# A change to a kernel

A Trainium2 kernel in Tile. Each change is traced through the code before it is run; then its result is given, and at the end why.

## The inputs

From the reference program:

~~~python
D_MODEL = 1024
BATCH = 1
SEQ = 512
DEPTH = 1
CHUNK = 64
CONV_WIDTH = 31
CONV_DIM = D_MODEL
RWKV_DIM = D_MODEL
RWKV_HEAD = 64
RWKV_HEADS = RWKV_DIM // RWKV_HEAD
DECAY_LORA = 64
AAA_LORA = 64
GATE_LORA = 128
D_FF = 4 * D_MODEL
N_BRANCH = 2
RMS_EPS = 1e-6
LN_EPS = 1e-5
GN_EPS = 64e-5
RWKV_COLS = 3 * RWKV_DIM + DECAY_LORA + AAA_LORA + GATE_LORA
IN_COLS = 2 * CONV_DIM + RWKV_COLS + N_BRANCH * D_MODEL
kernel_name = 'hybrid_conformer_rwkv7_adaln_block'
_first_inputs = setup_inputs
_narrow_inputs = setup_inputs
~~~

The reference program's inputs, by name, type and shape:

~~~text
x: float32 [1, 512, 1024]
c: float32 [1, 1024]
w_ada: float32 [1, 1024, 6144]
b_ada: float32 [1, 6144]
g_norm1: float32 [1, 1024]
w_in: float32 [1, 1024, 7424]
conv_w: float32 [1, 31, 1024]
conv_b: float32 [1, 1024]
conv_ln_g: float32 [1, 1024]
conv_ln_b: float32 [1, 1024]
w_conv_pw: float32 [1, 1024, 1024]
b_conv_pw: float32 [1, 1024]
rwkv_mix: float32 [1, 3328]
rwkv_w0: float32 [1, 1024]
rwkv_w2: float32 [1, 64, 1024]
rwkv_a0: float32 [1, 1024]
rwkv_a2: float32 [1, 64, 1024]
rwkv_g2: float32 [1, 128, 1024]
rwkv_k_k: float32 [1, 1024]
rwkv_k_a: float32 [1, 1024]
rwkv_r_k: float32 [1, 16, 64]
rwkv_gn_g: float32 [1, 1024]
rwkv_gn_b: float32 [1, 1024]
w_rwkv_o: float32 [1, 1024, 1024]
w_out: float32 [1, 1024, 1024]
g_norm2: float32 [1, 1024]
w_ff1: float32 [1, 1024, 4096]
w_ff2: float32 [1, 4096, 1024]
g_final: float32 [1024]
~~~

## The kernel

This version passes the check below.

~~~python
from contextlib import ExitStack
import concourse.bass as bass
import concourse.tile as tile
from concourse import mybir
from concourse._compat import with_exitstack
F32 = mybir.dt.float32
F32R = mybir.dt.float32r
AF = mybir.ActivationFunctionType
ALU = mybir.AluOpType
AX = mybir.AxisListType
PSUM = bass.MemoryType.PSUM
P = 128
T = 512
D = 1024
KC = 8
C = 64
NCH = 8
TAPS = 31
PAD = TAPS - 1
KAPPA = 0.6065306597126334
VEC = {}
_n = 0
for _name, _w in (
    ("c", 8), ("b_ada", 48), ("g_norm1", 8), ("conv_b", 8), ("ln_g", 8), ("ln_b", 8), ("b_pw", 8),
    ("mix", 26), ("w0", 8), ("a0", 8), ("k_k", 8), ("k_a", 8), ("r_k", 8), ("gn_g", 8), ("gn_b", 8),
    ("g_norm2", 8), ("g_final", 8), ("conv_w", 8 * TAPS),
):
    VEC[_name] = (_n, _w)
    _n += _w
NVEC = _n
CST = {}
_n = 0
for _name, _w in (("e4", 512), ("ident", 128), ("gmask", 128), ("blk", 128), ("blk32", 32)):
    CST[_name] = (_n, _w)
    _n += _w
NCST = _n
@with_exitstack
def tile_block(ctx: ExitStack, tc: tile.TileContext, xT, vec, cst, x0, w_ada, w_in, w2a2, g2w,
               w_pw, w_o, w_out, w_ff1, w_ff2, out, dbg=None):
    nc = tc.nc
    sb = ctx.enter_context(tc.tile_pool(name="sb", bufs=1))
    pools = {}
    ps = ctx.enter_context(tc.tile_pool(name="ps", bufs=1, space=PSUM))
    dve, act, pool, pe = nc.vector, nc.scalar, nc.gpsimd, nc.tensor
    cnt = [0]
    def nm(s):
        cnt[0] += 1
        return f"{s}{cnt[0]}"
    A2 = {"BK", "Pt", "s4", "X", "tm", "TT", "kk", "co", "w2t"}
    def t2k(shape=(P, T), dt=F32, tag="t2k", bufs=9):
        home = sb if tag == "t2k" else pools["A2" if tag in A2 else "A"]
        return home.tile(list(shape), dt, name=nm(tag), tag=tag, bufs=bufs)
    def b8(dt=F32, shape=(P, 4, T)):
        return sb.tile(list(shape), dt, name=nm("b8"), tag="b8", bufs=4)
    def g8(dt=F32, shape=(P, 4, T)):
        return pools["B"].tile(list(shape), dt, name=nm("g8"), tag="g8", bufs=8)
    def psum(tag, bufs, shape=(P, T)):
        return ps.tile(list(shape), F32, name=nm(tag), tag=tag, bufs=bufs)
    def pmisc(shape=(P, T)):
        return psum("misc", 2, shape)
    vt = sb.tile([P, NVEC], F32, name="vt")
    ct = sb.tile([P, NCST], F32, name="ct")
    def V(name, j=0, w=1):
        o = VEC[name][0] + j
        return vt[:, o:o + w]
    def K(name):
        o, w = CST[name]
        return ct[:, o:o + w]
    ident, gmask, blk, blk32 = (K(n) for n in ("ident", "gmask", "blk", "blk32"))
    ones = sb.tile([P, P], F32, name="ones")
    pool.memset(ones, 1.0)
    cmask = sb.tile([P, T], F32, name="cmask")
    pool.memset(cmask, 1.0)
    pool.memset(cmask.rearrange("p (c t) -> p c t", t=C)[:, :, 0:1], 0.0)
    e4 = K("e4").rearrange("p (q c) -> p q c", c=P)
    cols = sb.tile([P, 136], F32, name="cols")
    ada = cols[:, 0:48]
    mix1 = cols[:, 48:74]
    ka1 = cols[:, 74:82]
    G1 = cols[:, 82:90]
    G2 = cols[:, 90:98]
    eps = cols[:, 98:101]
    csil = cols[:, 104:112]
    for i, e in enumerate((1e-6, 1e-5, 64e-5)):
        pool.memset(eps[:, i:i + 1], e)
    def ada_sum(m, half, pieces, alloc, by_pe=()):
        c0 = m * D + half * 512
        acc = sb.tile([P, 512], F32, name=nm("asum"), tag="asum", bufs=2)
        kc, first, rest = 0, True, []
        for n in pieces:
            wa = alloc(n)
            nc.sync.dma_start(wa, w_ada[kc * P:(kc + n) * P, c0:c0 + 512].rearrange("(k p) c -> p k c", p=P))
            for i in range(n):
                if kc in by_pe:
                    rest.append((wa[:, i, :], csil[:, kc:kc + 1]))
                elif first:
                    dve.tensor_scalar(acc, wa[:, i, :], csil[:, kc:kc + 1], None, ALU.mult)
                    first = False
                else:
                    dve.scalar_tensor_tensor(acc, wa[:, i, :], csil[:, kc:kc + 1], acc, ALU.mult, ALU.add)
                kc += 1
        return rest + [(acc, ones[:, 0:1])]
    def ada_col(m, sums):
        pc = psum("conv", 1, (P, 8))
        for half in range(2):
            for j in range(4):
                o = pc[:, half * 4 + j:half * 4 + j + 1]
                for i, (w, col) in enumerate(sums[half]):
                    pe.matmul(o, w[:, j * P:(j + 1) * P], col, start=i == 0, stop=i == len(sums[half]) - 1)
        dve.tensor_tensor(ada[:, m * 8:m * 8 + 8], pc, V("b_ada", m * 8, 8), ALU.add)
    def ada_part(m, pieces, alloc):
        ada_col(m, [ada_sum(m, half, pieces, alloc) for half in range(2)])
    def rms_sum(src, ssum, kc, eng):
        if kc == 0:
            act.activation(ssum, src, AF.Square)
        else:
            sq = sb.tile([P, T], F32, name=nm("nsq"), tag="nsq", bufs=2)
            act.activation(sq, src, AF.Square)
            eng.tensor_tensor(ssum, ssum, sq, ALU.add)
    def bcast_rows(dst, rows):
        for q in range(4):
            pe.matmul(dst[:, q * P:(q + 1) * P], e4[:, q, :], rows, start=True, stop=True)
    def rms_finish(ssum, ei, ps_alloc=pmisc):
        pq = ps_alloc((P, P))
        ssum = ssum if isinstance(ssum, list) else [ssum]
        for q in range(4):
            for i, sm in enumerate(ssum):
                pe.matmul(pq[32 * q:32 * q + 32, :], ones[:, 0:32], sm[:, q * P:(q + 1) * P], start=i == 0,
                          stop=i == len(ssum) - 1, tile_position=(0, 32 * q))
        rt = sb.tile([P, P], F32, name=nm("nrm"), tag="nrm", bufs=1)
        act.activation(rt, pq, AF.Sqrt, scale=1.0 / D, bias=eps[:, ei:ei + 1])
        dve.reciprocal(rt, rt)
        pr = ps_alloc((P, T))
        bcast_rows(pr, rt)
        return pr
    def pair(al=None):
        t = [(al or b8)(F32R) for _ in range(2)]
        return lambda kc: t[kc // 4][:, kc % 4, :]
    last, last_low = [None], [None]
    def wload(src, r0, c0, keep=None, eng=None):
        raw = (keep or sb).tile([P, KC, P], F32, name=nm("raw"), tag="kraw" if keep else "raw", bufs=4 if keep else 2)
        nc.sync.dma_start(raw, src[r0:r0 + D, c0:c0 + P].rearrange("(k p) c -> p k c", p=P))
        wH = sb.tile([P, KC, P], F32R, name=nm("wH"), tag="wH", bufs=2)
        wL = sb.tile([P, KC, P], F32R, name=nm("wL"), tag="wL", bufs=2)
        act.copy(wH, raw)
        i = (eng or pool).tensor_tensor(wL, raw, wH, ALU.subtract)
        if not eng:
            last_low[0] = i
        return wH, wL, raw
    def wmul(w, aH, aL):
        wH, wL, raw = w
        acc = psum("mm", 2)
        for kc in range(KC):
            pe.matmul(acc, wH[:, kc, :], aH(kc), start=kc == 0, stop=False)
            pe.matmul(acc, wH[:, kc, :], aL(kc), start=False, stop=False)
            last[0] = pe.matmul(acc, wL[:, kc, :], aH(kc), start=False, stop=kc == KC - 1)
        return acc
    def dense(src, r0, c0, aH, aL):
        return wmul(wload(src, r0, c0), aH, aL)
    def after_dense():
        return tc.issue_after(last[0].ins)
    def shift_col(dst, raw, col):
        with tc.issue_after(last_low[0].ins):
            pool.tensor_tensor(raw, raw, col.unsqueeze(2).to_broadcast([P, KC, P]), ALU.mult)
        red = t2k((P, P))
        dve.reduce_sum(red, raw.rearrange("p k c -> p c k"), AX.X)
        with after_dense():
            pe.matmul(dst, red, ones[:, 0:1], start=True, stop=True)
    def w_in_block(c0):
        return dense(w_in, 0, c0, hH, hL)
    def shifted(acc, dst, j):
        act.activation(dst, acc, AF.Copy, scale=mix1[:, j:j + 1])
        dve.scalar_tensor_tensor(dst[:, 1:T], acc[:, 0:T - 1], V("mix", j), dst[:, 1:T], ALU.mult, ALU.add)
    st0 = ExitStack()
    start = st0.enter_context(tc.tile_pool(name="start", bufs=1))
    nc.sync.dma_start(vt, vec)
    xt = [start.tile([P, 4, T], F32, name=nm("xb"), tag="xb", bufs=2) for i in range(2)]
    for i in range(4):
        nc.sync.dma_start(xt[i // 2][:, i % 2 * 2:i % 2 * 2 + 2, :], xT[i * 256:(i + 1) * 256].rearrange("(k p) t -> p k t", p=P))
    act.activation(csil, V("c", 0, 8), AF.Silu)
    x0f = lambda kc: xt[kc // 4][:, kc % 4, :]
    wan = lambda n: start.tile([P, n, 512], F32, name=nm("wa"), tag="wa", bufs=4)
    ssum = t2k()
    for kc in range(KC):
        rms_sum(x0f(kc), ssum, kc, dve)
    a0 = ada_sum(1, 0, (4, 4), wan, (5,))
    nc.sync.dma_start(ct[:, 0:512], cst[:, 0:512])
    pr = rms_finish(ssum, 0)
    rs = t2k()
    act.copy(rs, pr)
    for kc in range(KC):
        pool.tensor_tensor(x0f(kc), x0f(kc), rs, ALU.mult)
    a1 = ada_sum(1, 1, (4, 2, 2), wan, ())
    ada_col(1, [a0, a1])
    dve.scalar_tensor_tensor(G1, ada[:, 8:16], 1.0, V("g_norm1", 0, 8), ALU.add, ALU.mult)
    early = [D, 0, D + P, P]
    ew = [wload(w_in, 0, c0, start, eng) for c0, eng in zip(early[:2], (dve, pool))]
    gal = lambda dt: start.tile([P, 4, T], dt, name=nm("g8"), tag="g8", bufs=4)
    gH, gL = pair(gal), pair(gal)
    for kc in range(KC):
        act.activation(gH(kc), x0f(kc), AF.Copy, scale=G1[:, kc:kc + 1])
        dve.scalar_tensor_tensor(gL(kc), x0f(kc), G1[:, kc:kc + 1], gH(kc), ALU.mult, ALU.subtract)
    dve.tensor_scalar(mix1, V("mix", 0, 26), -1.0, 1.0, ALU.mult, ALU.add)
    dve.tensor_scalar(ka1, V("k_a", 0, 8), -1.0, 1.0, ALU.mult, ALU.add)
    eacc = []
    def early_mul(i):
        ea = start.tile([P, T], F32, name=nm("ea"), tag="ea", bufs=4)
        act.copy(ea, wmul(ew[i], gH, gL))
        eacc.append(ea)
    early_mul(0)
    early_mul(1)
    ew += [wload(w_in, 0, c0, start) for c0 in early[2:]]
    ada_part(0, (4, 4), wan)
    early_mul(2)
    early_mul(3)
    nc.sync.dma_start(ct[:, 512:], cst[:, 512:])
    hH, hL = pair(), pair()
    for kc in range(KC):
        t = t2k()
        dve.tensor_scalar(t, x0f(kc), G1[:, kc:kc + 1], ada[:, kc:kc + 1], ALU.mult, ALU.add)
        act.copy(hH(kc), t)
        dve.tensor_tensor(hL(kc), t, hH(kc), ALU.subtract)
    R0 = 2 * D
    xwa = sb.tile([P, T], F32, name="xwa")
    sgx = sb.tile([P, T], F32, name="sgx")
    shifted(w_in_block(R0 + 3 * D), xwa, 24)
    act.activation(xwa[0:64, :], xwa[0:64, :], AF.Tanh)
    shifted(w_in_block(R0 + 3 * D + P), sgx, 25)
    act.activation(sgx, sgx, AF.Sigmoid)
    pcol = psum("conv", 1, (P, 4))
    for i in range(4):
        shift_col(pcol[:, i:i + 1], ew[i][2], ada[:, 0:8])
    ecol = cols[:, 112:116]
    act.copy(ecol, pcol)
    zs = {}
    for p in range(2):
        act.activation(eacc[2 * p], eacc[2 * p], AF.Sigmoid, bias=ecol[:, 2 * p:2 * p + 1])
        zs[p] = sb.tile([P, PAD + T], F32, name=nm("z"), tag="z", bufs=3)
        pool.memset(zs[p][:, 0:PAD], 0.0)
        dve.scalar_tensor_tensor(zs[p][:, PAD:], eacc[2 * p + 1], ecol[:, 2 * p + 1:2 * p + 2], eacc[2 * p], ALU.add, ALU.mult)
    st0.close()
    csum = sb.tile([P, T], F32, name="csum")
    dram = ctx.enter_context(tc.tile_pool(name="dram", bufs=1, space=bass.MemoryType.DRAM))
    conv_d = [dram.tile([P, T], F32, name=f"conv{j}", tag=f"conv{j}") for j in range(KC)]
    def conv_in(p):
        acc_b = w_in_block(D + p * P)
        sz = t2k(tag="cv", bufs=2)
        act.activation(sz, acc_b, AF.Sigmoid)
        z = sb.tile([P, PAD + T], F32, name=nm("z"), tag="z", bufs=3)
        pool.memset(z[:, 0:PAD], 0.0)
        acc_a = w_in_block(p * P)
        dve.tensor_tensor(z[:, PAD:], acc_a, sz, ALU.mult)
        return z
    def conv_taps(p, z):
        acc = psum("conv", 1)
        w = lambda j: V("conv_w", p * TAPS + j)
        act.activation(acc, z[:, 0:T], AF.Identity, scale=w(0), bias=V("conv_b", p))
        o = csum if p == 0 else t2k(tag="co", bufs=1)
        for j in range(1, TAPS):
            dve.scalar_tensor_tensor(acc if j < TAPS - 1 else o, z[:, j:j + T], w(j), acc, ALU.mult, ALU.add)
        nc.sync.dma_start(conv_d[p], o)
        if p:
            (dve if p == 7 else pool).tensor_tensor(csum, csum, o, ALU.add)
    NB = 2
    yo_d = dram.tile([D, T], F32, name="yo_d")
    def r3(ap):
        return ap.rearrange("p (c t) -> p c t", t=C)
    def atile(tag, shape, bufs=1):
        return pools["A2" if tag in A2 else "A"].tile(list(shape), F32, name=nm(tag), tag=tag, bufs=bufs)
    class Grp:
        pass
    def group_k(g):
        G = Grp()
        blocks = [g * NB + b for b in range(NB)]
        G.k, G.a, G.sg, G.vb = [], [], [], []
        pss = pmisc((P, NB, P))
        for b, p in enumerate(blocks):
            k = t2k(tag="kk", bufs=2)
            shifted(w_in_block(R0 + D + p * P), k, 8 + p)
            G.k.append(k)
            w2t = pools["A2"].tile([P, P], F32, name=nm("w2t"), tag="w2t", bufs=2)
            nc.sync.dma_start(w2t, w2a2[:, p * P:(p + 1) * P])
            with after_dense():
                pw = pmisc()
                pe.matmul(pw, w2t[0:64, :], xwa[0:64, :], start=True, stop=True)
                pa = pmisc()
                pe.matmul(pa, w2t[64:128, :], xwa[64:128, :], start=True, stop=True)
            sg = t2k()
            act.activation(sg, pw, AF.Sigmoid, bias=V("w0", p))
            a = t2k()
            act.activation(a, pa, AF.Sigmoid, bias=V("a0", p))
            G.sg.append(sg)
            G.a.append(a)
        for b, p in enumerate(blocks):
            sq = t2k()
            act.activation(sq, G.k[b], AF.Square, scale=V("k_k", p))
            with after_dense():
                for q in range(4):
                    pe.matmul(pss[32 * q:32 * q + 32, b, :], blk32, sq[:, q * P:(q + 1) * P], start=True, stop=True,
                              tile_position=(0, 32 * q))
        rn = t2k((P, NB, P), tag="rn", bufs=1)
        G.sqrt = act.activation(rn, pss, AF.Sqrt)
        dve.tensor_scalar(rn, rn, 1e-12, None, ALU.max)
        dve.reciprocal(rn, rn)
        G.rn = rn
        return G
    def group_prep(g, G):
        blocks = [g * NB + b for b in range(NB)]
        G.AR = atile("AR", (P, NB, NCH, 2 * C))
        G.UV = atile("UV", (P, NB, NCH, 2, C))
        G.bkT = atile("bkT", (P, NB, NCH, 2, C))
        G.G = atile("G", (P, NB, 2, NCH, P))
        G.PC = atile("PC", (P, NB, NCH), 2)
        Pts, Pis, BKs, kps = [], [], [], []
        for b, p in enumerate(blocks):
            cum = G.sg[b]
            dve.tensor_tensor_scan(cum, cmask, cum, 0.0, ALU.mult, ALU.add)
            Pt = atile("Pt", (P, NCH, C + 1), 2)
            pool.memset(Pt[:, :, 0:1], 1.0)
            with tc.issue_after(G.sqrt.ins):
                act.activation(Pt[:, :, 1:], r3(cum), AF.Exp, scale=-KAPPA)
            pool.tensor_copy(G.PC[:, b, :], Pt[:, :, C])
            Pi = t2k()
            with tc.issue_after(G.sqrt.ins):
                act.activation(Pi, cum, AF.Exp, scale=KAPPA)
            Pts.append(Pt)
            Pis.append(Pi)
        def decay_k(b, p):
            k, a = G.k[b], G.a[b]
            prn = pmisc()
            with after_dense():
                bcast_rows(prn, G.rn[:, b, :])
            kkn = t2k()
            dve.scalar_tensor_tensor(kkn, k, V("k_k", p), prn, ALU.mult, ALU.mult)
            dve.scalar_tensor_tensor(G.AR[:, b, :, 0:C], r3(kkn), -1.0, Pts[b][:, :, 0:C], ALU.mult, ALU.mult)
            BK = atile("BK", (P, NCH, 3 * C), 2)
            pool.tensor_tensor(kkn, kkn, a, ALU.mult)
            dve.tensor_tensor(BK[:, :, C:2 * C], r3(kkn), r3(Pis[b]), ALU.mult)
            act.activation(a, a, AF.Identity, scale=V("k_a", p), bias=ka1[:, p:p + 1])
            kp = t2k()
            pool.tensor_tensor(kp, k, a, ALU.mult)
            dve.tensor_tensor(BK[:, :, 0:C], r3(kp), r3(Pis[b]), ALU.mult)
            act.copy(BK[64:128, :, 2 * C:3 * C], BK[64:128, :, 0:C])
            BKs.append(BK)
            kps.append(kp)
        def load_r(b, p):
            r = t2k()
            shifted(w_in_block(R0 + p * P), r, p)
            return r
        def mul_r(b, p, r):
            dve.tensor_tensor(G.AR[:, b, :, C:2 * C], r3(r), Pts[b][:, :, 1:], ALU.mult)
            dve.scalar_tensor_tensor(r, r, V("r_k", p), kps[b], ALU.mult, ALU.mult)
        def load_v(b, p):
            v = t2k()
            shifted(w_in_block(R0 + 2 * D + p * P), v, 16 + p)
            return v
        def products(b, p, r, v):
            BK = BKs[b]
            for cq in range(2):
                pt = pmisc((P, 4, 2, C))
                for i in range(4):
                    pe.transpose(pt[:, i].rearrange("p e t -> p (e t)"), BK[:, cq * 4 + i, 0:2 * C], ident)
                cs = slice(cq * 4, cq * 4 + 4)
                act.copy(G.bkT[:, b, cs, 0, :], pt[:, :, 0, :])
                act.copy(G.bkT[0:64, b, cs, 1, :], pt[64:128, :, 1, :])
                act.copy(G.bkT[64:128, b, cs, 1, :], pt[0:64, :, 1, :])
            for e in range(2):
                for cq in range(2):
                    pg = pmisc((P, 4, P))
                    for i in range(4):
                        c = cq * 4 + i
                        pe.matmul(pg[:, i, :], BK[64 * e:64 * e + 64, c, C * e:C * e + 2 * C],
                                  G.AR[64 * e:64 * e + 64, b, c, :], start=True, stop=True)
                    dve.tensor_tensor(G.G[:, b, e, cq * 4:cq * 4 + 4, :], pg,
                                      gmask.unsqueeze(1).to_broadcast([P, 4, P]), ALU.mult)
            pb = pmisc()
            pe.matmul(pb, blk, r, start=True, stop=True)
            G.vb.append(t2k(tag="vb", bufs=4))
            dve.tensor_tensor(G.vb[b], pb, v, ALU.mult)
            pv = pmisc((P, 4, 2, C))
            for i in range(4):
                pe.transpose(pv[:, i].rearrange("p e t -> p (e t)"), v[:, i * P:(i + 1) * P], ident)
            for par in range(2):
                for e in range(2):
                    act.copy(G.UV[64 * e:64 * e + 64, b, par::2, e, :], pv[64 * par:64 * par + 64, :, e, :])
        rs, vs = [], []
        rs.append(load_r(0, blocks[0]))
        decay_k(0, blocks[0])
        mul_r(0, blocks[0], rs[0])
        vs.append(load_v(0, blocks[0]))
        decay_k(1, blocks[1])
        rs.append(load_r(1, blocks[1]))
        mul_r(1, blocks[1], rs[1])
        with after_dense():
            products(0, blocks[0], rs[0], vs[0])
        vs.append(load_v(1, blocks[1]))
        with after_dense():
            products(1, blocks[1], rs[1], vs[1])
    def group_solve(G):
        U = NB * NCH
        AD = atile("s4", (P, 2, NB, NCH, 32), 2)
        for q in range(4):
            d, e = q % 2, 1 - q // 2
            for h in range(2):
                act.copy(AD[32 * q:32 * q + 32, h], G.G[32 * q:32 * q + 32, :, e, :, 32 * d:32 * d + 32])
        AT = atile("s4", (P, 32, 32), 2)
        dve.transpose(AT, AD.rearrange("p h b c t -> p t (h b c)"))
        X = atile("X", (P, 32, 16))
        nc.sync.dma_start(X, x0.rearrange("p (t c) -> p t c", c=16))
        tmp = atile("tm", (P, 144))
        for s in range(31):
            n, w = 31 - s, s // 2 + 1
            tv = tmp[:, 0:n * w].rearrange("p (t c) -> p t c", c=w)
            dve.tensor_tensor(tv, AT[:, s + 1:32, s].unsqueeze(2).to_broadcast([P, n, w]),
                              X[:, s, 0:w].unsqueeze(1).to_broadcast([P, n, w]), ALU.mult)
            dve.tensor_tensor(X[:, s + 1:32, 0:w], X[:, s + 1:32, 0:w], tv, ALU.add)
        Xf = atile("s4", (P, 32, 16, 2), 2)
        act.copy(Xf[:, :, :, 0], X)
        dve.stream_shuffle(Xf[:, :, :, 1], X, [(i + 16) % 32 for i in range(32)])
        Xv = Xf.rearrange("p t c h -> p t (c h)")
        T1 = atile("s4", (P, 32, 32), 2)
        dve.transpose(T1.rearrange("p u c -> p c u"), Xv.rearrange("p t c -> p c t"))
        TT = atile("TT", (P, 32, 32))
        G.solved = dve.transpose(TT.rearrange("p u t -> p t u"), Xv)
        for q in range(4):
            d, e = q % 2, 1 - q // 2
            act.copy(G.G[32 * q:32 * q + 32, :, e, :, 32 * d:32 * d + 32],
                     TT[32 * q:32 * q + 32, 0:U, :].rearrange("p (b c) t -> p b c t", b=NB))
        G.T1, G.TT = T1, TT
    def group_solve2(G):
        U = NB * NCH
        T1, TT = G.T1, G.TT
        W = atile("s4", (P, U, 32), 2)
        pw = pmisc((P, U, 32))
        px = pmisc((P, NB, NCH, 32))
        for lo in (0, 64):
            e = 1 - lo // 64
            for u in range(U):
                pe.matmul(pw[lo + 32:lo + 64, u, :], G.G[lo:lo + 32, u // NCH, e, u % NCH, 32:64], T1[lo:lo + 32, u, :],
                          start=True, stop=True, tile_position=(lo, lo + 32))
            act.copy(W[lo + 32:lo + 64], pw[lo + 32:lo + 64])
            for u in range(U):
                pe.matmul(px[lo:lo + 32, u // NCH, u % NCH, :], W[lo + 32:lo + 64, u, :], TT[lo + 32:lo + 64, u, :],
                          start=True, stop=True, tile_position=(lo + 32, lo))
            act.copy(G.G[lo:lo + 32, :, e, :, 32:64], px[lo:lo + 32])
    def group_chain(G):
        Y = atile("Yt", (P, NCH, NB, C))
        S = None
        heads = [(b, e) for b in range(NB) for e in range(2)]
        for c in range(NCH):
            pf = psum("ch", 2, (P, NB, C))
            for b, e in heads:
                lo, ot = 64 * e, 64 * (1 - e)
                if S is not None:
                    pe.matmul(pf[ot:ot + 64, b, :], G.AR[lo:lo + 64, b, c, 0:C], S[lo:lo + 64, b, :],
                              start=True, stop=False)
                pe.matmul(pf[ot:ot + 64, b, :], G.G[lo:lo + 64, b, e, c, 0:C], G.UV[lo:lo + 64, b, c, e, :],
                          start=S is None, stop=True)
            Fs = atile("F", (P, NB, C), 2)
            act.copy(Fs, pf)
            pu = psum("ch", 2, (P, NB, C))
            for b, e in heads:
                ot = 64 * (1 - e)
                pe.matmul(pu[ot:ot + 64, b, :], G.G[ot:ot + 64, b, e, c, 0:C], Fs[ot:ot + 64, b, :],
                          start=True, stop=True)
            act.copy(G.UV[64:128, :, c, 0, :], pu[64:128])
            dve.tensor_copy(G.UV[0:64, :, c, 1, :], pu[0:64])
            if c < NCH - 1:
                pn = psum("ch", 2, (P, NB, C))
                for b, e in heads:
                    lo = 64 * e
                    pe.matmul(pn[lo:lo + 64, b, :], G.bkT[:, b, c, e, :], G.UV[:, b, c, e, :], start=True, stop=True)
                Sn = atile("S", (P, NB, C), 2)
                pcb = G.PC[:, :, c].unsqueeze(2).to_broadcast([P, NB, C])
                if S is None:
                    dve.tensor_tensor(Sn, pn, pcb, ALU.mult)
                else:
                    sp = atile("sp", (P, NB, C))
                    dve.tensor_tensor(sp, pn, S, ALU.add)
                    dve.tensor_tensor(Sn, sp, pcb, ALU.mult)
            if c % 2 == 0:
                py = psum("Y", 1, (P, 2, NB, C))
            for b, e in heads:
                lo = 64 * e
                o = py[lo:lo + 64, c % 2, b, :]
                if S is not None:
                    pe.matmul(o, G.AR[lo:lo + 64, b, c, C:2 * C], S[lo:lo + 64, b, :], start=True, stop=False)
                pe.matmul(o, G.G[:, b, e, c, C:2 * C], G.UV[:, b, c, e, :], start=S is None, stop=True)
            if c % 2 == 1:
                act.copy(Y[:, c - 1:c + 1], py)
            if c < NCH - 1:
                S = Sn
        return Y
    def group_post(g, G, Y, keep=False):
        N = NCH * NB
        Yv = Y.rearrange("p c b i -> p (c b) i")
        st = atile("st", (P, 4, N))
        dve.reduce_sum(st[:, 0, :], Yv, AX.X)
        dve.tensor_scalar(st[:, 0, :], st[:, 0, :], 1.0 / C, None, ALU.mult)
        dve.tensor_tensor(Yv, Yv, st[:, 0, :].unsqueeze(2).to_broadcast([P, N, C]), ALU.subtract)
        sq = atile("sq", (P, N, C))
        act.activation(sq, Yv, AF.Square)
        dve.reduce_sum(st[:, 1, :], sq, AX.X)
        act.activation(st[:, 2, :], st[:, 1, :], AF.Sqrt, scale=1.0 / C, bias=eps[:, 2:3])
        dve.reciprocal(st[:, 3, :], st[:, 2, :])
        dve.tensor_tensor(Yv, Yv, st[:, 3, :].unsqueeze(2).to_broadcast([P, N, C]), ALU.mult)
        for b in range(NB):
            p = g * NB + b
            o = G.vb[b]
            pt = pmisc()
            for c in range(NCH):
                for lo in (0, 64):
                    pe.matmul(pt[lo:lo + 64, c * C:(c + 1) * C], Y[lo:lo + 64, c, b, :], ident[lo:lo + 64, lo:lo + 64],
                              start=True, stop=True)
            dve.scalar_tensor_tensor(o, pt, V("gn_g", p), o, ALU.mult, ALU.add)
            g2t = pools["A"].tile([P, P], F32, name=nm("g2t"), tag="g2t", bufs=2)
            nc.sync.dma_start(g2t, g2w[:, p * P:(p + 1) * P])
            pg = pmisc()
            pe.matmul(pg, g2t, sgx, start=True, stop=True)
            dve.scalar_tensor_tensor(o, o, V("gn_b", p), pg, ALU.add, ALU.mult)
            if g < 3:
                nc.sync.dma_start(yo_d[p * P:(p + 1) * P, :], o)
    stA, stA2 = ExitStack(), ExitStack()
    pools["A"] = stA.enter_context(tc.tile_pool(name="rwkv", bufs=1))
    pools["A2"] = stA2.enter_context(tc.tile_pool(name="rwkv2", bufs=1))
    GT0 = R0 + 3 * D + 2 * P
    gate_d = [dram.tile([P, T], F32, name=f"gate{j}", tag=f"gate{j}") for j in range(16)]
    def gate_in(j):
        t = t2k(tag="cv", bufs=2)
        act.activation(t, w_in_block(GT0 + j * P), AF.Sigmoid)
        nc.sync.dma_start(gate_d[j], t)
    def gate_out(j):
        t = t2k()
        nc.sync.dma_start(t, gate_d[j])
        return t
    def window(items):
        for kind, j in items:
            if kind == "g":
                gate_in(j)
                continue
            zs[j] = conv_in(j)
            with tc.issue_after(G.solved.ins):
                conv_taps(j, zs[j])
    conv_sched = [[2, 3], [4, 5], [6, 7], []]
    gate_sched = [range(0, 3), range(3, 6), range(6, 10), range(10, 16)]
    G = group_k(0)
    group_prep(0, G)
    for g in range(4):
        group_solve(G)
        if g == 0:
            conv_taps(0, zs[0])
            conv_taps(1, zs[1])
        win = [("c", p) for p in conv_sched[g]] + [("g", j) for j in gate_sched[g]]
        window(win[:2])
        with after_dense():
            group_solve2(G)
        if g == 3:
            pm = psum("conv", 1)
            pe.matmul(pm, ones, csum, start=True, stop=True)
            mean = t2k(tag="mean", bufs=1)
            act.activation(mean, pm, AF.Copy, scale=1.0 / D)
            vsum = csum
            ct8 = []
            for j in range(KC):
                ct8.append(t2k())
                nc.sync.dma_start(ct8[j], conv_d[j])
            for j in range(KC):
                t = ct8[j]
                dve.tensor_tensor(t, t, mean, ALU.subtract)
                rms_sum(t, vsum, j, dve)
            plr = rms_finish(vsum, 1, lambda shape: psum("conv", 1, shape))
            stA2.close()
        Y = group_chain(G)
        if g == 3:
            break
        window(win[2:])
        Gn = group_k(g + 1)
        group_prep(g + 1, Gn)
        group_post(g, G, Y)
        G = Gn
    group_post(3, G, Y)
    stC = ExitStack()
    cpool = stC.enter_context(tc.tile_pool(name="convh", bufs=1))
    cal = lambda dt: cpool.tile([P, 4, T], dt, name=nm("c8"), tag="c8", bufs=4)
    cH, cL = pair(cal), pair(cal)
    for j in range(KC):
        t = ct8[j]
        dve.tensor_tensor(t, t, plr, ALU.mult)
        act.activation(t, t, AF.Silu, scale=V("ln_g", j), bias=V("ln_b", j))
        act.copy(cH(j), t)
        dve.tensor_tensor(cL(j), t, cH(j), ALU.subtract)
    adac = lambda n: cpool.tile([P, n, 512], F32, name=nm("adac"), tag="adac", bufs=2)
    window(win[2:])
    for j in range(KC):
        gt = gate_out(j)
        acc = dense(w_pw, 0, j * P, cH, cL)
        dve.scalar_tensor_tensor(gt, acc, V("b_pw", j), gt, ALU.add, ALU.mult)
        nc.sync.dma_start(gate_d[j], gt)
        if j in (0, 2):
            if j == 0:
                sums = []
            sums.append(ada_sum(2, j // 2, (1,) * 8, adac))
        if j == 4:
            with after_dense():
                ada_col(2, sums)
            sums = [ada_sum(4, 0, (1,) * 8, adac)]
    yH, yL = pair(), pair()
    for j in range(KC):
        if j < 6:
            t = t2k()
            nc.sync.dma_start(t, yo_d[j * P:(j + 1) * P, :])
        else:
            t = G.vb[j - 6]
        act.copy(yH(j), t)
        dve.tensor_tensor(yL(j), t, yH(j), ALU.subtract)
    stC.close()
    stA.close()
    pools["B"] = ctx.enter_context(tc.tile_pool(name="late", bufs=1))
    adan = lambda n: pools["B"].tile([P, n, 512], F32, name=nm("adaw"), tag="adaw", bufs=2)
    mH, mL = pair(g8), pair(g8)
    x1t = [pools["B"].tile([P, 4, T], F32, name=nm("x1"), tag="x1", bufs=2) for i in range(2)]
    x1 = lambda j: x1t[j // 4][:, j % 4, :]
    for j in range(KC):
        gt, m1 = gate_out(8 + j), gate_out(j)
        acc = dense(w_o, 0, j * P, yH, yL)
        dve.tensor_tensor(gt, acc, gt, ALU.mult)
        dve.tensor_tensor(gt, gt, m1, ALU.add)
        act.copy(mH(j), gt)
        dve.tensor_tensor(mL(j), gt, mH(j), ALU.subtract)
        if j == 1:
            sums.append(ada_sum(4, 1, (4, 4), adan))
        if j == 3:
            with after_dense():
                ada_col(4, sums)
            dve.scalar_tensor_tensor(G2, ada[:, 32:40], 1.0, V("g_norm2", 0, 8), ALU.add, ALU.mult)
        if j == 4:
            sums = [ada_sum(3, 0, (4, 4), adan)]
        if j in (3, 6):
            i = j // 6
            nc.sync.dma_start(x1t[i], xT[i * 512:(i + 1) * 512].rearrange("(k p) t -> p k t", p=P))
    ssum = t2k()
    gH, gL = pair(g8), pair(g8)
    EARLY = 3
    for j in range(KC):
        acc = dense(w_out, 0, j * P, mH, mL)
        dve.scalar_tensor_tensor(x1(j), acc, ada[:, 16 + j:17 + j], x1(j), ALU.mult, ALU.add)
        act.activation(gH(j), x1(j), AF.Copy, scale=G2[:, j:j + 1])
        dve.scalar_tensor_tensor(gL(j), x1(j), G2[:, j:j + 1], gH(j), ALU.mult, ALU.subtract)
        rms_sum(x1(j), ssum, j, dve)
        if j == 1:
            sums.append(ada_sum(3, 1, (4, 4), adan))
        if j == 3:
            with after_dense():
                ada_col(3, sums)
            pcol = psum("conv", 1, (P, 4))
            for f in range(EARLY):
                raw = pools["B"].tile([P, KC, P], F32, name=nm("kraw"), tag="kraw", bufs=2)
                nc.sync.dma_start(raw, w_ff1[:, f * P:(f + 1) * P].rearrange("(k p) c -> p k c", p=P))
                shift_col(pcol[:, f:f + 1], raw, ada[:, 24:32])
            fcol = cols[:, 116:116 + EARLY]
            act.copy(fcol, pcol[:, 0:EARLY])
    rH, rL = pair(g8), pair(g8)
    def relu2(f, src, bias=None):
        t = t2k()
        if bias is None:
            act.activation(t, src, AF.Relu)
        else:
            act.activation(t, src, AF.Relu, bias=bias)
        dve.tensor_tensor(t, t, t, ALU.mult)
        act.copy(rH(f), t)
        dve.tensor_tensor(rL(f), t, rH(f), ALU.subtract)
    pr = rms_finish(ssum, 0)
    h2H, h2L = pair(), pair()
    for kc in range(KC):
        t = t2k()
        dve.scalar_tensor_tensor(t, x1(kc), G2[:, kc:kc + 1], pr, ALU.mult, ALU.mult)
        act.activation(h2H(kc), t, AF.Identity, bias=ada[:, 24 + kc:25 + kc])
        dve.scalar_tensor_tensor(h2L(kc), t, ada[:, 24 + kc:25 + kc], h2H(kc), ALU.add, ALU.subtract)
    eacc = []
    for f in range(EARLY):
        ea = t2k()
        act.copy(ea, dense(w_ff1, 0, f * P, gH, gL))
        eacc.append(ea)
    for f in range(EARLY):
        dve.tensor_tensor(eacc[f], eacc[f], pr, ALU.mult)
        relu2(f, eacc[f], fcol[:, f:f + 1])
    for g in range(4):
        if g:
            rH, rL = pair(g8), pair(g8)
        for f in range(0 if g else EARLY, 8):
            relu2(f, dense(w_ff1, 0, (g * 8 + f) * P, h2H, h2L))
            if g == 0 and f in (3, 4):
                sums = sums + [ada_sum(5, f - 3, (4, 4), adan)] if f == 4 else [ada_sum(5, 0, (4, 4), adan)]
            if g == 0 and f == 6:
                with after_dense():
                    ada_col(5, sums)
        if g == 0:
            ssum = t2k()
        for j in range(KC):
            acc = dense(w_ff2, g * D, j * P, rH, rL)
            dve.scalar_tensor_tensor(x1(j), acc, ada[:, 40 + j:41 + j], x1(j), ALU.mult, ALU.add)
            if g == 3:
                rms_sum(x1(j), ssum, j, dve)
    pr = rms_finish(ssum, 0)
    for j in range(KC):
        y = t2k()
        dve.scalar_tensor_tensor(y, x1(j), V("g_final", j), pr, ALU.mult, ALU.mult)
        nc.sync.dma_start(out[j * P:(j + 1) * P, :], y)
_INS = ["xT", "vec", "cst", "x0", "w_ada", "w_in", "w2a2", "g2w", "w_pw", "w_o", "w_out", "w_ff1", "w_ff2"]
def _consts():
    import numpy as np
    c = np.zeros((P, NCST), np.float32)
    def put(name, a):
        o, w = CST[name]
        c[:, o:o + w] = a
    i = np.arange(P)
    put("ident", np.eye(P, dtype=np.float32))
    s, t = (i % 64)[:, None], (i % 64)[None, :]
    put("gmask", np.where((i < 64)[None, :], t > s, t >= s))
    put("blk", (i // 64)[:, None] == (i // 64)[None, :])
    put("blk32", (i // 64)[:, None] == (np.arange(32) // 16)[None, :])
    q = np.arange(4)
    put("e4", (i[:, None, None] == 32 * q[None, :, None] + 16 * (i // 64)[None, None, :]).reshape(P, 512))
    tt, cc = np.arange(32)[None, :, None], np.arange(16)[None, None, :]
    return c, (tt == 2 * cc + (i % 32 // 16)[:, None, None]).reshape(P, 512).astype(np.float32)
def _layout(inputs):
    import numpy as np
    def col(a):
        return np.asarray(a).reshape(-1, P).T
    I = {k: np.asarray(v) for k, v in inputs.items()}
    parts = {
        "c": col(I["c"]), "b_ada": col(I["b_ada"]), "g_norm1": col(I["g_norm1"]), "conv_b": col(I["conv_b"]),
        "ln_g": col(I["conv_ln_g"]), "ln_b": col(I["conv_ln_b"]), "b_pw": col(I["b_conv_pw"]),
        "mix": col(I["rwkv_mix"]), "w0": col(I["rwkv_w0"]), "a0": col(I["rwkv_a0"]), "k_k": col(I["rwkv_k_k"]),
        "k_a": col(I["rwkv_k_a"]), "r_k": col(I["rwkv_r_k"]), "gn_g": col(I["rwkv_gn_g"]), "gn_b": col(I["rwkv_gn_b"]),
        "g_norm2": col(I["g_norm2"]), "g_final": col(I["g_final"]),
        "conv_w": I["conv_w"].reshape(TAPS, 8, P).transpose(2, 1, 0).reshape(P, 8 * TAPS),
    }
    return {
        "xT": I["x"][0].T, "vec": np.concatenate([parts[n] for n in VEC], axis=1), "cst": _consts()[0], "x0": _consts()[1],
        "w_ada": I["w_ada"][0], "w_in": I["w_in"][0],
        "w2a2": np.concatenate([I["rwkv_w2"][0], I["rwkv_a2"][0]], axis=0), "g2w": I["rwkv_g2"][0],
        "w_pw": I["w_conv_pw"][0], "w_o": I["w_rwkv_o"][0], "w_out": I["w_out"][0],
        "w_ff1": I["w_ff1"][0], "w_ff2": I["w_ff2"][0],
    }
def kernel(**inputs):
    import numpy as np
    import concourse.bacc as bacc
    from concourse.bass_utils import run_bass_kernel_spmd
    nc = bacc.Bacc("TRN2", target_bir_lowering=False, num_devices=1)
    laid = _layout(inputs)
    arrays, args = {}, []
    for name in _INS:
        a = np.ascontiguousarray(laid[name])
        arrays[f"in_{name}_dram"] = a
        args.append(nc.dram_tensor(f"in_{name}_dram", a.shape, mybir.dt.from_np(a.dtype), kind="ExternalInput").ap())
    args.append(nc.dram_tensor("out_0_dram", (D, T), F32, kind="ExternalOutput").ap())
    with tile.TileContext(nc) as tc:
        tile_block(tc, *args)
    r = run_bass_kernel_spmd(nc, [arrays], core_ids=[0])
    return np.ascontiguousarray(r.results[0]["out_0_dram"].T)[None]
~~~

## The check

Each version is built for the chip and then run in the instruction-level simulator with its race detector on. The run must end, and the outputs must be finite and agree with the reference within bounds. A version can fail by a data race, a semaphore race, a deadlock, NaN or inf, wrong values, a read of memory that it has not written, or a refusal by the build. The simulator fills memory that was never written with NaN and refuses most reads of bytes that still belong to an earlier tile. Tile gives a tile its slot at its first write; tiles of one tag take their slots in the order in which the code first writes them, while other ready work may be reordered; a deadlock over slots is found when the kernel is built. The race detector takes semaphore waits and drains, with what follows from them, as order. Queue order serves between TensorE's matmuls and transposes, except in the row-tile case below; on another engine it does not order a compute instruction's write after an earlier compute instruction's read, whatever the distance. It also counts as data races, when nothing orders them, two engines on one PSUM bank and 32-partition quadrant, reads included; two matmuls from different row tiles of one tiling mode into one bank and quadrant; and two Pool instructions in which different Q7 cores both read or both write the same 16 partitions, the cores being counted from each operand's start partition. A wait on an engine's compute instruction covers its earlier compute instructions. Most reads of SBUF or PSUM bytes last written under another tensor's name are refused, padding included.

## Change 1, to the kernel above

~~~diff
--- before.py
+++ after.py
@@ -262,7 +262,8 @@
         if p:
             (dve if p == 7 else pool).tensor_tensor(csum, csum, o, ALU.add)
     NB = 2
-    yo_d = dram.tile([D, T], F32, name="yo_d")
+    yo_d = [dram.tile([P, T], F32, name=f"yo{j}", tag=f"yo{j}") for j in range(KC)]
+    vb_d = [dram.tile([P, T], F32, name=f"vb{j}", tag=f"vb{j}") for j in range(KC)]
     def r3(ap):
         return ap.rearrange("p (c t) -> p c t", t=C)
     def atile(tag, shape, bufs=1):
@@ -375,8 +376,9 @@
                                       gmask.unsqueeze(1).to_broadcast([P, 4, P]), ALU.mult)
             pb = pmisc()
             pe.matmul(pb, blk, r, start=True, stop=True)
-            G.vb.append(t2k(tag="vb", bufs=4))
-            dve.tensor_tensor(G.vb[b], pb, v, ALU.mult)
+            vb = t2k()
+            dve.tensor_tensor(vb, pb, v, ALU.mult)
+            nc.sync.dma_start(vb_d[g * NB + b], vb)
             pv = pmisc((P, 4, 2, C))
             for i in range(4):
                 pe.transpose(pv[:, i].rearrange("p e t -> p (e t)"), v[:, i * P:(i + 1) * P], ident)
@@ -444,7 +446,7 @@
                           start=True, stop=True, tile_position=(lo + 32, lo))
             act.copy(G.G[lo:lo + 32, :, e, :, 32:64], px[lo:lo + 32])
     def group_chain(G):
-        Y = atile("Yt", (P, NCH, NB, C))
+        Y = atile("Yt", (P, NCH // 2, NB, 2, C))
         S = None
         heads = [(b, e) for b in range(NB) for e in range(2)]
         for c in range(NCH):
@@ -470,7 +472,7 @@
                 for b, e in heads:
                     lo = 64 * e
                     pe.matmul(pn[lo:lo + 64, b, :], G.bkT[:, b, c, e, :], G.UV[:, b, c, e, :], start=True, stop=True)
-                Sn = atile("S", (P, NB, C), 2)
+                Sn = atile("S", (P, NB, C), 3)
                 pcb = G.PC[:, :, c].unsqueeze(2).to_broadcast([P, NB, C])
                 if S is None:
                     dve.tensor_tensor(Sn, pn, pcb, ALU.mult)
@@ -478,22 +480,23 @@
                     sp = atile("sp", (P, NB, C))
                     dve.tensor_tensor(sp, pn, S, ALU.add)
                     dve.tensor_tensor(Sn, sp, pcb, ALU.mult)
-            if c % 2 == 0:
-                py = psum("Y", 1, (P, 2, NB, C))
-            for b, e in heads:
-                lo = 64 * e
-                o = py[lo:lo + 64, c % 2, b, :]
-                if S is not None:
-                    pe.matmul(o, G.AR[lo:lo + 64, b, c, C:2 * C], S[lo:lo + 64, b, :], start=True, stop=False)
-                pe.matmul(o, G.G[:, b, e, c, C:2 * C], G.UV[:, b, c, e, :], start=S is None, stop=True)
             if c % 2 == 1:
-                act.copy(Y[:, c - 1:c + 1], py)
+                py = psum("Y", 1, (P, NB, 2, C))
+                for b, e in heads:
+                    lo = 64 * e
+                    for cc, Sc in ((c - 1, Sp), (c, S)):
+                        o = py[64 * (cc % 2):64 * (cc % 2) + 64, b, e, :]
+                        if Sc is not None:
+                            pe.matmul(o, G.AR[lo:lo + 64, b, cc, C:2 * C], Sc[lo:lo + 64, b, :], start=True, stop=False)
+                        pe.matmul(o, G.G[:, b, e, cc, C:2 * C], G.UV[:, b, cc, e, :], start=Sc is None, stop=True)
+                act.copy(Y[:, c // 2], py)
+            Sp = S
             if c < NCH - 1:
                 S = Sn
         return Y
     def group_post(g, G, Y, keep=False):
         N = NCH * NB
-        Yv = Y.rearrange("p c b i -> p (c b) i")
+        Yv = Y.rearrange("p c b e i -> p (c b e) i")
         st = atile("st", (P, 4, N))
         dve.reduce_sum(st[:, 0, :], Yv, AX.X)
         dve.tensor_scalar(st[:, 0, :], st[:, 0, :], 1.0 / C, None, ALU.mult)
@@ -506,12 +509,12 @@
         dve.tensor_tensor(Yv, Yv, st[:, 3, :].unsqueeze(2).to_broadcast([P, N, C]), ALU.mult)
         for b in range(NB):
             p = g * NB + b
-            o = G.vb[b]
+            o = t2k(tag="vb", bufs=2)
+            nc.sync.dma_start(o, vb_d[p])
+            G.vb.append(o)
             pt = pmisc()
-            for c in range(NCH):
-                for lo in (0, 64):
-                    pe.matmul(pt[lo:lo + 64, c * C:(c + 1) * C], Y[lo:lo + 64, c, b, :], ident[lo:lo + 64, lo:lo + 64],
-                              start=True, stop=True)
+            for c in range(NCH // 2):
+                pe.transpose(pt[:, c * P:(c + 1) * P], Y[:, c, b].rearrange("p e i -> p (e i)"), ident)
             dve.scalar_tensor_tensor(o, pt, V("gn_g", p), o, ALU.mult, ALU.add)
             g2t = pools["A"].tile([P, P], F32, name=nm("g2t"), tag="g2t", bufs=2)
             nc.sync.dma_start(g2t, g2w[:, p * P:(p + 1) * P])
@@ -519,7 +522,7 @@
             pe.matmul(pg, g2t, sgx, start=True, stop=True)
             dve.scalar_tensor_tensor(o, o, V("gn_b", p), pg, ALU.add, ALU.mult)
             if g < 3:
-                nc.sync.dma_start(yo_d[p * P:(p + 1) * P, :], o)
+                nc.sync.dma_start(yo_d[p], o)
     stA, stA2 = ExitStack(), ExitStack()
     pools["A"] = stA.enter_context(tc.tile_pool(name="rwkv", bufs=1))
     pools["A2"] = stA2.enter_context(tc.tile_pool(name="rwkv2", bufs=1))
@@ -608,7 +611,7 @@
     for j in range(KC):
         if j < 6:
             t = t2k()
-            nc.sync.dma_start(t, yo_d[j * P:(j + 1) * P, :])
+            nc.sync.dma_start(t, yo_d[j])
         else:
             t = G.vb[j - 6]
         act.copy(yH(j), t)
~~~

### Trace

1. The hunks.
- `yo_d` becomes eight DRAM tiles; eight new DRAM tiles `vb_d`.
- `products`: `vb` comes from tag `t2k` (9 slots) and is stored to `vb_d[g * NB + b]`.
- `Y` becomes (P, 4, NB, 2, C), 4 KiB per partition as before.
- Tag `S` goes from 2 to 3 slots.
- The Y matmuls run on odd `c` only, for chunks `c - 1` and `c`, into `py` (P, NB, 2, C), PSUM tag `Y`, one slot; new name `Sp`.
- `Yv` is regrouped as `(c b e)`.
- `group_post`: `o` has tag `vb`, 2 slots, loaded from `vb_d[p]`; identity matmuls become four `pe.transpose`.
- Store and load use `yo_d[p]` and `yo_d[j]`.

2. States. Call the state written on trip c `S_c`. Trip 0: S is None, `Sp = S` gives None, then `S = Sn` = S_0. Trip 1: pairs (0, None), (1, S_0). Trip 3: (2, S_1), (3, S_2), with `Sn` = S_3 already written. Trip 7: no `Sn`; (6, S_5), (7, S_6). Each chunk gets the state of the chunk before it. Are three slots enough? On trip 3, S_1, S_2 and S_3 are live: three. S_4 needs the slot of S_1, last read by trip 3's Y matmuls, which do not depend on S_4. No cycle forms.

3. Deferred operands. Chunk `c - 1` reads `G.UV[:, b, cc, e, :]`, completed on trip `c - 1` by `act.copy(G.UV[64:128, :, c, 0, :], ...)` and `dve.tensor_copy(G.UV[0:64, :, c, 1, :], ...)`. Later trips write only their own `c` index, so those bytes stand. `G.AR` and `G.G[..., C:2 * C]` are only read in the chain.

4. Place of `py`. 2 × 2 × 64 fp32 = 256 columns = 1 KiB, padded to one bank. All sixteen matmuls of a pair (twelve on trip 1) write one bank. The output is `o = py[64 * (cc % 2):64 * (cc % 2) + 64, b, e, :]`: the partitions now follow chunk parity, not the head. Before the change the output was `py[lo:lo + 64, ...]`, so head e = 0 wrote quadrants 0-1 and head e = 1 quadrants 2-3.

5. Tile positions. The Trainium skill, "TensorE: Matmul & The Clock Gate", states that the row of the tile position is the start partition of the SBUF operands and the column is the output's start partition. The state matmul `pe.matmul(o, G.AR[lo:lo + 64, b, cc, C:2 * C], Sc[lo:lo + 64, b, :], ...)` has K = 64, M = 64, row `lo`. The second matmul reads `G.G[:, b, e, cc, C:2 * C]`: K = 128, M = 64, a different tiling mode.

6. Trip 1, b = 0, in issue order:
- e=0, cc=0: K128, partitions 0-63, columns 0-63.
- e=0, cc=1: K64 row 0, partitions 64-127, columns 0-63; then K128.
- e=1, cc=0: K128, partitions 0-63, columns 64-127.
- e=1, cc=1: K64 row 64, partitions 64-127, columns 64-127; then K128.

The two K64 matmuls have row tiles 0 and 64, the same 64×64 mode, the same bank and quadrants 2-3. On trips 3, 5 and 7 the same pairing also occurs on quadrants 0-1, through `cc = c - 1`, and b = 1 repeats it.

7. Does anything order that pair? The Trainium skill, "PSUM — Partial Sum Buffer", states that different row tiles cannot use one bank at the same time, that software must synchronise them, and that two such writes into one bank × quadrant collide; disjoint columns give no protection in its bank rule. The check accepts queue order between TensorE instructions except across row tiles. Tile gives two TensorE instructions queue order only, and adds no wait for two row tiles that write one PSUM tile with no other engine's access between. Two K128 matmuls lie between the pair, but these are queue neighbours, not waits. A semaphore chain would need TensorE to wait, between the two or at the second K64 matmul, on something that followed the first. Its inputs are `G.AR[64:128]`, written in `group_prep`, and S_0, written by `dve.tensor_tensor(Sn, pn, pcb, ALU.mult)` on trip 0, which the first K64 matmul needs as well. The only other-engine access to `py` is `act.copy(Y[:, c // 2], py)`, after all matmuls. Nothing orders the pair through these inputs: likely a PSUM race at g = 0, c = 1.

8. Why do similar passing lines not meet it? In `pf`, e = 0 has row 0 and output `ot` = 64, e = 1 has row 64 and output 0: different quadrants. `pu` has row and output both `ot`. In `products`, each `e` takes its own `pg = pmisc(...)`. The old `py` tied row `lo` to output `lo`. The new `py` is the place where two row tiles share a quadrant.

9. Written-bits. Each `start=True` clears the bank's bits on two quadrants, but each group's `start=False` matmul follows its own `start=True` directly, and no closed group is added to later. In program order the sums are right.

10. Layout. `py[64*par + t, b, e, i]` holds token t of chunk 2c' + par. `Yv` has 4 × 2 × 2 = 16 = `N` groups of 64 channels, one head each, so the norm is unchanged. `Y[:, c, b]` is 128 × 128; its transpose puts (e, i) on partitions and tokens c·128 to c·128 + 127 in columns of `pt`. Four transposes fill 512 columns. fp32 in, fp32 PSUM out, SBUF source: legal.

11. `vb`. `vb_d[p]` is written in `group_prep(g)` and read in `group_post(g)`; `g` is the parameter of `group_prep`, so indices 0-7 match, and Tile orders the two DMAs through the tile. In `group_post(3)` two `vb` tiles fill two slots and are read as `G.vb[j - 6]` before `stA.close()`. `yo_d[0..5]` are written for g < 3 and only those are read.

12. `t2k` slots. At `products(0)`: sg and Pi were last read by `decay_k`, `a` by `kp`, kp by `mul_r`. Live are r0, r1, v0, plus `vb`: 4 of 9. `vb` is freed by its store. Space: `vb` shrinks by 4 KiB and `S` grows by 512 bytes.

13. Forecast. Values, slots and DRAM traffic close. The riskiest access is the state matmul into `py` from rows 0 and 64 onto the same quadrants of one bank, with only queue order between them. It is present on every schedule, first on trip 1 of group 0, so the race detector should report it.

Verdict before the run: it fails with a data race (chance of passing: 10 in 100).

### Result

The version failed with a data race.

~~~text
PsumBankConflict: PSUM bank conflict (core 0): PE WRITE(Y209_1428) and the earlier PE WRITE(Y209_1428) both use PSUM bank 7, partitions 64-95, and nothing orders them: the earlier instruction is PE instruction #674 and engine PE is only synchronized with PE instructions through #668. PSUM collision: two Tensor Engine matmuls from different row tiles (stationary operands at SBUF partitions 64 and 0, tiling mode 64x64) write the same PSUM bank quadrant (partitions 64-127 and 64-127) without ordering. The PE array runs different row tiles of one tiling mode concurrently; on trn2 this is NRT error 1004 (PSUM_COLLISION) at 4 or more fp32 columns per matmul and silently wrong sums at 1-2 columns.
Prior Instruction I-1433 :  PE Matmult out=[dt.float32@Y209_1428_set+16448:[[256, 64], [1, 64]]] in=[dt.float32@S202_1399_set+8192:[[128, 64], [1, 64]], dt.float32@AR105_650_set+131264:[[2048, 64], [1, 64]]] start_tensor_calc=True stop_tensor_calc=False tile_size=(64, 64) tile_position=(64, 64) 
Current Instruction I-1436 :  PE Matmult out=[dt.float32@Y209_1428_set+16512:[[256, 64], [1, 64]]] in=[dt.float32@S202_1399_set+64:[[128, 64], [1, 64]], dt.float32@AR105_650_set+1216:[[2048, 64], [1, 64]]] start_tensor_calc=True stop_tensor_calc=False tile_size=(64, 64) tile_position=(0, 64) 
~~~

## Trying a fix

Steps 6 and 7 found it. I-1433 is row 64 (b=0, e=1) and I-1436 row 0 (b=1, e=0), both 64x64, onto partitions 64-127 of bank 7; PE is synchronized only through #668, before #674. Each head parity needs its own `py`, separated by its evacuation.

~~~diff
--- before.py
+++ after.py
@@ -482,13 +482,14 @@
                     dve.tensor_tensor(Sn, sp, pcb, ALU.mult)
             if c % 2 == 1:
-                py = psum("Y", 1, (P, NB, 2, C))
-                for b, e in heads:
+                for e in range(2):
                     lo = 64 * e
-                    for cc, Sc in ((c - 1, Sp), (c, S)):
-                        o = py[64 * (cc % 2):64 * (cc % 2) + 64, b, e, :]
-                        if Sc is not None:
-                            pe.matmul(o, G.AR[lo:lo + 64, b, cc, C:2 * C], Sc[lo:lo + 64, b, :], start=True, stop=False)
-                        pe.matmul(o, G.G[:, b, e, cc, C:2 * C], G.UV[:, b, cc, e, :], start=Sc is None, stop=True)
-                act.copy(Y[:, c // 2], py)
+                    py = psum("Y", 1, (P, NB, C))
+                    for b in range(NB):
+                        for cc, Sc in ((c - 1, Sp), (c, S)):
+                            o = py[64 * (cc % 2):64 * (cc % 2) + 64, b, :]
+                            if Sc is not None:
+                                pe.matmul(o, G.AR[lo:lo + 64, b, cc, C:2 * C], Sc[lo:lo + 64, b, :], start=True, stop=False)
+                            pe.matmul(o, G.G[:, b, e, cc, C:2 * C], G.UV[:, b, cc, e, :], start=Sc is None, stop=True)
+                    act.copy(Y[:, c // 2, :, e, :], py)
             Sp = S
             if c < NCH - 1:
~~~

Each `py` now meets one row tile of the 64x64 mode. Tag `Y` has one slot, so the first write for e = 1 waits for the ScalarE copy of e = 0, and that copy waits for its matmuls; the next pair waits likewise. PSUM stays at eight banks, and the two copies fill every element of `Y[:, c // 2]`. No slot cycle appears. The remaining risk is a fault hidden behind the first, in the `vb_d` traffic or the new transposes, and it looks small. Chance of passing: 88 in 100.

The patched version passed the check.

The patched version passed, so no race remains in the simulator and no second fault lay behind the first; it was not run on a chip. The patch cures the fault: the single slot of tag `Y` puts a wait between the matmuls of the two head parities. It makes e = 1's `py` matmuls wait for e = 0's `act.copy`; the rest of the change stays. "Each head parity needs its own `py`" is too strong: a semaphore between the row tiles would also do.

## Why change 1 failed

The rule comes from the message and the Trainium skill, "PSUM — Partial Sum Buffer", which agree: different row tiles of one tiling mode may not write one bank and quadrant at once, and software must order them. In the old kernel the output was `py[lo:lo + 64, ...]`, so the row tiles wrote different quadrants; the change chose the output partitions by chunk parity, so both row tiles wrote the same ones.

On a chip, no wait keeps the two apart, and an overlap at 64 columns raises error 1004; whether the intervening 128-row matmuls prevent overlap is not run.

The trace in hindsight. The forecast was right. Steps 6 and 7 decided it, on trip 1, quadrants 2-3. The message names the next pair, (b=0, e=1) with (b=1, e=0), which step 6 does not list: its "b = 1 repeats it" is the pair inside b = 1. The same rule covers it, and the patched version separates both kinds of pair.

Step 6's "the same bank and quadrants 2-3" holds. Step 7's "Nothing orders the pair" about b = 0 goes too far for this run: by step 6's order that pair is I-1430 and I-1433, and the report names I-1436 against I-1433 instead, so I-1430 was likely among the instructions through #668 that PE already knew complete. What ordered that pair is not shown. Step 12 is false in that sg was last read by `decay_k`: its last read is the `AF.Exp` activation that writes `Pi`, before `decay_k` is called. The tile is dead by `products` either way, and the eight `t2k` tiles of `ct8` are written after the last `group_prep`, so "4 of 9" stands.

To carry over. When a change moves a matmul's PSUM output partitions or its operands' start partition, list row tile, tiling mode, bank and quadrant for every matmul into that tile, across all loop indices. Two row tiles of one mode on one bank and quadrant need something that separates or orders them, for example separate PSUM tiles, different quadrants, a semaphore, an explicit drain, or a single 128-row matmul.
